# A change to a kernel

A Trainium2 kernel in raw Bass for eight cores. Each change is traced through the code before it is run; then its result is given, and at the end why.

## The inputs

From the reference program:

~~~python
D_MODEL = 1024
BATCH = 8
SEQ = 2048
DEPTH = 4
DEC_BATCH = 128
DEC_SEQ = 4
N_MIXERS = 3
N_A = (DEPTH + 2) // 3
N_B = (DEPTH + 1) // 3
N_C = DEPTH // 3
EPS = 1e-6
CHUNK = 128
D_SGU = D_MODEL
HEADS_A = 8
HD_A = D_SGU // HEADS_A
D_RNN = D_MODEL
HEADS_B = 16
HD_B = D_RNN // HEADS_B
CONV_W = 4
LRU_C = 8.0
D_S5 = D_MODEL
GROUP_C = 16
G_C = D_S5 // GROUP_C
P_C = 64
D_FF = 4 * D_MODEL
def setup_inputs(seed: int = 0) -> dict:
    key = jax.random.key(seed)
    ks = list(jax.random.split(key, 40))
    f32 = jnp.float32
    def nrm(idx, shape, scale):
        return jax.random.normal(ks[idx], shape, f32) * scale
    u_lam = jax.random.uniform(ks[20], (N_B, D_RNN), f32, minval=0.9, maxval=0.999)
    s_lam = u_lam ** (1.0 / LRU_C)
    lam = jnp.log(s_lam) - jnp.log1p(-s_lam)
    lam_im = jnp.broadcast_to(jnp.pi * jnp.arange(P_C, dtype=f32), (N_C, G_C, P_C)) + nrm(25, (N_C, G_C, P_C), 0.01)
    log_dt = jax.random.uniform(ks[26], (N_C, G_C), f32, minval=math.log(1e-3), maxval=math.log(1e-1))
    return {
        'x_prompt': nrm(0, (BATCH, SEQ, D_MODEL), 1.0),
        'x_sample': nrm(1, (DEC_BATCH, DEC_SEQ, D_MODEL), 1.0),
        'state_rglru_conv': nrm(2, (N_B, DEC_BATCH, CONV_W - 1, D_RNN), 1.0),
        'state_rglru_h': nrm(3, (N_B, DEC_BATCH, D_RNN), 0.5),
        'state_s5_re': nrm(4, (N_C, DEC_BATCH, G_C, P_C), 0.5),
        'state_s5_im': nrm(5, (N_C, DEC_BATCH, G_C, P_C), 0.5),
        'norm_mix': 1.0 + nrm(6, (DEPTH, D_MODEL), 0.01),
        'norm_ffn': 1.0 + nrm(7, (DEPTH, D_MODEL), 0.01),
        'norm_f': 1.0 + nrm(8, (D_MODEL,), 0.01),
        'w_ff1': nrm(9, (DEPTH, D_MODEL, D_FF), D_MODEL ** -0.5),
        'w_ff2': nrm(10, (DEPTH, D_FF, D_MODEL), D_FF ** -0.5),
        'w_in_a': nrm(11, (N_A, D_MODEL, 2 * D_SGU), D_MODEL ** -0.5),
        'sgu_g': 1.0 + nrm(12, (N_A, D_SGU), 0.01),
        'w_s': nrm(13, (N_A, HEADS_A, CHUNK, CHUNK), CHUNK ** -0.5),
        'b_s': 1.0 + nrm(14, (N_A, HEADS_A, CHUNK), 0.01),
        'w_out_a': nrm(15, (N_A, D_SGU, D_MODEL), D_SGU ** -0.5),
        'w_in_b': nrm(16, (N_B, D_MODEL, 2 * D_RNN), D_MODEL ** -0.5),
        'conv_w': nrm(17, (N_B, CONV_W, D_RNN), CONV_W ** -0.5),
        'conv_b': nrm(18, (N_B, D_RNN), 0.01),
        'w_a': nrm(19, (N_B, HEADS_B, HD_B, HD_B), HD_B ** -0.5),
        'b_a': nrm(21, (N_B, D_RNN), 0.01),
        'w_x': nrm(22, (N_B, HEADS_B, HD_B, HD_B), HD_B ** -0.5),
        'b_x': nrm(23, (N_B, D_RNN), 0.01),
        'lam': lam,
        'w_out_b': nrm(24, (N_B, D_RNN, D_MODEL), D_RNN ** -0.5),
        'w_in_c': nrm(27, (N_C, D_MODEL, D_S5), D_MODEL ** -0.5),
        'lam_re': -0.5 + nrm(28, (N_C, G_C, P_C), 0.01),
        'lam_im': lam_im,
        'log_dt': log_dt,
        'b_re': nrm(29, (N_C, G_C, P_C, GROUP_C), (2.0 * GROUP_C) ** -0.5),
        'b_im': nrm(30, (N_C, G_C, P_C, GROUP_C), (2.0 * GROUP_C) ** -0.5),
        'c_re': nrm(31, (N_C, G_C, GROUP_C, P_C), (2.0 * P_C) ** -0.5),
        'c_im': nrm(32, (N_C, G_C, GROUP_C, P_C), (2.0 * P_C) ** -0.5),
        'd_skip': nrm(33, (N_C, D_S5), 0.5),
        'w_glu': nrm(34, (N_C, D_S5, 2 * D_MODEL), D_S5 ** -0.5),
    }
~~~

## The kernel

This version passes the check below. Parts that the changes do not touch are left out, as marked.

~~~python
import numpy as np
import concourse.bass as bass
import concourse.mybir as mybir
from concourse.bass_utils import run_bass_kernel_spmd
F32 = mybir.dt.float32
BF16 = mybir.dt.bfloat16
I32 = mybir.dt.int32
AF = mybir.ActivationFunctionType
ALU = mybir.AluOpType
AXX = mybir.AxisListType.X
NCORES = 8
D = 1024
# ... lines 13 to 17 left out
TILES = [(0, 512), (512, 512), (1024, 512), (1536, 512), (2048, 64)]
# ... lines 19 to 29 stand in the diff
for _s in STAGES:
    A0[_s], D0[_s], M0[_s] = _a, _d, _m
    _a, _d, _m = _a + JOBS[KIND[_s]][0], _d + JOBS[KIND[_s]][1], _m + JOBS[KIND[_s]][2]
# ... lines 33 to 38 stand in the diff
    return A0["ffn%d" % l] + (min(9 * t + 10, 45) if q == 0 else 45 + 40 * (q - 1) + 8 * t + 8) + between
# ... lines 40 to 43 left out
    for i, st in enumerate(STEPS):
# ... lines 45 to 59 left out
    before = A0["mix1"] + norms + 4 * k
    half = 2 if k < RG else 1
    return before + half if what == "x" else before + 2 * half
def build():
    nc = bass.Bass("TRN2", target_bir_lowering=False)
    pe, act, dve, pool, sp = nc.tensor, nc.scalar, nc.vector, nc.gpsimd, nc.sync
    def din(name, shape):
        return nc.dram_tensor(name, list(shape), F32, kind="ExternalInput").ap()
    def dout(name, shape):
        return nc.dram_tensor(name, list(shape), F32, kind="ExternalOutput").ap()
    I = {}
    for nm, shp in [("xp", [NP, D]), ("xs", [NS, D]), ("st_conv", [NSEQ * 3, D]), ("st_h", [NSEQ, D]),
                    ("st_re", [NSEQ, 4096]), ("st_im", [NSEQ, 4096]),
                    ("norm_mix", [4, D]), ("norm_ffn", [4, D]), ("norm_f", [D]),
                    ("w_ff1", [4, D, 4 * D]), ("w_ff2", [4, 4 * D, D]),
                    ("w_in_a", [2, D, 2 * D]), ("sgu_g", [2, D]), ("w_s", [2, 8, 128, 128]), ("b_s", [2, 8, 128]),
                    ("w_out_a", [2, D, D]), ("w_in_b", [1, D, 2 * D]), ("conv_w", [1, 4, D]), ("conv_b", [1, D]),
# ... lines 77 to 82 left out
        I[nm] = din(nm, shp)
    O = {}
    for nm, shp in [("y_p", [NP, D]), ("y_s", [NS, D]), ("v_s", [2, NS, D]), ("conv_p", [3, D]), ("h_p", [D]),
                    ("conv_s", [NSEQ * 3, D]), ("h_s", [NSEQ, D]), ("sre_p", [4096]), ("sim_p", [4096]),
                    ("sre_s", [NSEQ, 4096]), ("sim_s", [NSEQ, 4096])]:
        O[nm] = dout(nm, shp)
    x = nc.alloc_sbuf_tensor("x", [128, 8, NT], F32)
    W_at = (nc.sbuf_base + 63) // 64 * 64
# ... lines 91 to 93 left out
    onesb = nc.alloc_sbuf_tensor("onesb", [128, 128], BF16)
    identb = nc.alloc_sbuf_tensor("identb", [128, 128], BF16)
# ... lines 96 to 105 stand in the diff
    rs = [nc.alloc_sbuf_tensor("rs%d" % i, [128, 512], F32) for i in range(2)]
    ps = nc.alloc_psum_tensor("ps", [128, 8, 512], F32)
    region = (nc.sbuf_base + 63) // 64 * 64
    class Layout:
        def __init__(self):
            self.at = region
        def __call__(self, name, shape, dt):
            size = 2 if dt == BF16 else 4
            t = nc.alloc_sbuf_tensor_at(name, list(shape), dt, offset=self.at)
            self.at += (int(np.prod(shape[1:])) * size + 63) // 64 * 64
            assert self.at <= nc.sbuf_usable_end, name
            return t
    sem = nc.alloc_semaphore
# ... lines 119 to 125 stand in the diff
    s_act, s_dve = sem("s_act"), sem("s_dve")
    NCONST = 13
    class Ring:
        def __init__(self, first, full, free, size=4):
            self.first, self.full, self.free, self.size, self.k = first, full, free, size, 0
        def fill(self, n=1):
            if self.k + n > self.size:
                pe.wait_ge(self.free, self.k + n - self.size)
            bank = self.first + self.k % self.size
            self.k += n
            return bank
        def take(self, eng, n=1):
            eng.wait_ge(self.full, self.k + n)
            bank = self.first + self.k % self.size
            self.k += n
            return bank
    class Steps:
# ... lines 143 to 150 left out
        def seq(self, ins):
            self(ins)
            self.wait()
    def small(eng, out, in_, s):
        with nc.allow_non_contiguous_dma(reason="small parameters"):
            eng.dma_start(out=out, in_=in_).then_inc(s, 16)
# ... lines 157 to 166 stand in the diff
    f_rl = [lay("rl%d" % i, [128, 512], F32) for i in range(2)]
    s_h = sem("s_h")
    lay = Layout()
# ... lines 170 to 187 left out
    CHUNKS = [(t, ch, min(TILES[t][1], 128)) for t in range(5) for ch in range(max(1, TILES[t][1] // 128))]
    lay = Layout()
# ... lines 190 to 201 left out
    r_a = lay("ra", [128, 2, 2, 512], F32)
    r_im = lay("im", [128, 2, 512], F32)
    r_xe = lay("xext", [128, 2, 528], F32)
# ... lines 205 to 211 stand in the diff
        half = 2 if k < RG else 1
# ... lines 213 to 253 left out
    lay = Layout()
# ... lines 255 to 293 left out
    def ktw(c, d):
# ... lines 295 to 302 stand in the diff
        if kind == 0:
            wblocks += [I["w_in_a"][j, :, 0:1024], I["w_in_a"][j, :, 1024:2048], I["w_out_a"][j]]
# ... lines 305 to 310 left out
    def block_read(k):
        l, i = divmod(k, 11)
        st = "mix%d" % l
        if i >= 3:
# ... lines 315 to 321 stand in the diff
    def w_ready(k):
        pe.wait_ge(s_w[k % 4], 32 * (k // 4 + 1))
        return W[:, k % 4]
    def pool_weights(first, last):
        for k in range(first, last):
            if k >= 4:
                s, v = block_read(k - 4)
                pool.wait_ge(s, v)
            if k == 25:
                pool.wait_ge(s_sp, 8)
                pool.wait_ge(a_full, s5_a("y", 7))
            src = wblocks[k].rearrange("(kc p) f -> p kc f", p=128)
# ... lines 334 to 341 stand in the diff
        pool.memset(onesf[:], 1.0).then_inc(s_const, 1)
        pool.memset(onesb[:], 1.0).then_inc(s_const, 1)
        pool.wait_ge(s_const, 2)
        pool.affine_select(ident[:], onesf[:], pattern=[[-1, 128]], compare_op=ALU.is_equal, fill=0.0, base=0,
                           channel_multiplier=1).then_inc(s_const, 1)
        pool.affine_select(tril[:], onesf[:], pattern=[[1, 128]], compare_op=ALU.is_ge, fill=0.0, base=0,
                           channel_multiplier=-1).then_inc(s_const, 1)
        pool.affine_select(mask[:], onesf[:, 0:8], pattern=[[-16, 8]], compare_op=ALU.is_ge, fill=0.0, base=0,
                           channel_multiplier=1).then_inc(s_const, 1)
        pool.wait_ge(s_const, 5)
        pool.affine_select(mask[:], mask[:], pattern=[[16, 8]], compare_op=ALU.is_ge, fill=0.0, base=15,
                           channel_multiplier=-1).then_inc(s_const, 1)
# ... lines 354 to 361 stand in the diff
        for wt, nm in [(r_Wa, "w_a"), (r_Wx, "w_x")]:
            srcv = I[nm][0].rearrange("(c h2) i j -> h2 i c j", h2=2)
            for h2 in range(2):
                with nc.allow_non_contiguous_dma(reason="block diagonal"):
                    pool.dma_start(out=wt[64 * h2:64 * h2 + 64, :, 64 * h2:64 * h2 + 64],
                                   in_=srcv[h2]).then_inc(s_rw, 16)
# ... lines 368 to 379 stand in the diff
        sp.wait_ge(s_gz, j + 1)
        for b_ in range(NSEQ):
            sp.dma_start(out=g_wS32[4 * b_:4 * b_ + 4, :, 4 * b_:4 * b_ + 4], in_=g_w4[:]).then_inc(s_gwS, 16)
        sp.wait_ge(s_vf, j + 1)
        sp.dma_start(out=O["v_s"][j], in_=g_vg[1][:64].rearrange("p g t -> p (g t)")).then_inc(s_vout, 16)
        sp.wait_ge(s_vout, 16 * (j + 1))
        sp.sem_inc(s_stage, 1)
    def sp_ffn(st):
        begin(sp, st)
        sp.sem_inc(s_stage, 1)
# ... lines 390 to 392 left out
        sp.dma_start(out=p_raw[:, 0, :], in_=I["lam_re"][0].rearrange("g p -> (g p)").rearrange("(k q) -> k q", q=128)).then_inc(s_pl, 16)
        sp.dma_start(out=p_raw[:, 1, :], in_=I["lam_im"][0].rearrange("g p -> (g p)").rearrange("(k q) -> k q", q=128)).then_inc(s_pl, 16)
        sp.dma_start(out=p_raw[:8, 3, :], in_=I["d_skip"][0].rearrange("(c p) -> c p", p=128)).then_inc(s_pl, 16)
# ... lines 396 to 420 left out
        sp.dma_start(out=r_stin[0][:48, :], in_=I["st_conv"][:, :]).then_inc(s_rst, 16)
        sp.dma_start(out=r_stin[1][:16, :], in_=I["st_h"][:, :]).then_inc(s_rst, 16)
# ... lines 423 to 428 left out
        sp.dma_start(out=O["conv_s"], in_=r_stin[0][:48, :]).then_inc(s_rdma, 16)
        sp.wait_ge(ry_free, rg_out(3, 7) + 4)
        sp.dma_start(out=O["h_s"], in_=r_stin[1][:16, :]).then_inc(s_rdma, 16)
        sp.wait_ge(s_rdma, 96)
        sp.sem_inc(s_stage, 1)
    def sp_s5():
        begin(sp, "mix2")
        sp.dma_start(out=c_sin[:], in_=I["st_re"][:, :]).then_inc(s_x0d, 16)
        sp.wait_ge(a_full, s5_a("x0", 0))
        sp.dma_start(out=c_sin[:], in_=I["st_im"][:, :]).then_inc(s_x0d, 16)
# ... lines 439 to 449 left out
        with nc.allow_non_contiguous_dma(reason="state out"):
            for ri, nm in enumerate(["sre_p", "sim_p"]):
                sp.dma_start(out=O[nm].rearrange("(k q) -> q k", q=128), in_=c_Xp[:, ri]).then_inc(s_sod, 16)
        for ri, nm in enumerate(["sre_s", "sim_s"]):
            sp.wait_ge(d_free, D0["mix2"] + (64 if ri == 0 else 80))
            sp.dma_start(out=O[nm], in_=c_so[:]).then_inc(s_sod, 16)
# ... lines 456 to 474 stand in the diff
        sp_prep(1)
        sp_s5()
        sp_ffn("ffn2")
# ... lines 478 to 490 stand in the diff
    def out_a(b):
        return A0["out"] + min(b // 4 + 2, 5) + b + 1
    def pe_program():
        A, Dr = Ring(0, a_full, a_free), Ring(4, d_full, d_free)
# ... lines 495 to 499 left out
        def turn(bank, col0, in_ap, rows, cols):
            return pe.transpose(ps[:cols, bank, col0:col0 + rows], in_ap, ident[:rows, :rows])
        def norm(m, n):
            pe.wait_ge(s_sq, m + 1)
            bk = A.fill()
            acc(ps[:, bk, :n], [(onesb[:, :], sq[:, c, :n]) for c in range(8)], a_full)
        def out_proj(n, Wo, yb, first=0, last=8):
# ... lines 507 to 523 stand in the diff
            for ri in range(2):
                ins = turn(bk, 128 * ri, p_cdup[:, ri].rearrange("p d q -> p (d q)"), 128, 128)
            ins.then_inc(d_full, 1)
# ... lines 527 to 546 left out
        def ffn(l):
# ... lines 548 to 582 left out
            pe.drain().then_inc(s_stage, 1)
        def sgu(l, j):
# ... lines 585 to 600 stand in the diff
                        a_full)
            def mix(t, ch):
# ... lines 603 to 609 stand in the diff
                pm = ps[:, bk:bk + 2, :].rearrange("p b f -> p (b f)")
# ... lines 611 to 614 left out
                ins.then_inc(d_full, 2)
# ... lines 616 to 621 stand in the diff
            pe.wait_ge(s_gw, 16 * (j + 1))
            for hh in range(2):
                bk = Dr.fill()
# ... lines 625 to 634 stand in the diff
# ... lines 635 to 640 left out
                if t < 3:
                    v(t + 1, 2)
                    v(t + 1, 3)
# ... lines 644 to 649 stand in the diff
        def rg():
            st, wb0 = "mix1", 11
# ... lines 652 to 833 left out
        def out():
# ... lines 835 to 838 left out
            for t in range(5):
# ... lines 840 to 843 left out
                rows = min(w, 128)
                for bi in range(max(1, w // 128)):
                    for R, hh in ((A, 0), (Dr, 1)):
                        bk = R.fill()
# ... lines 848 to 855 stand in the diff
        ffn(1)
# ... lines 857 to 863 left out
    def act_program():
        A = Ring(0, a_full, a_free)
        own = Steps(act, s_act)
# ... lines 867 to 871 left out
        def norm_sq(t0, n):
            act.activation(out=sq[:, :, :n], in_=x[:, :, t0:t0 + n], func=AF.Square).then_inc(s_sq, 1)
        def norm_rt(m, n):
# ... lines 875 to 878 left out
            act.activation(out=rs[m % 2][:, :n], in_=ps[:, bk, :n], func=AF.Ln, scale=1.0 / D,
# ... lines 880 to 893 stand in the diff
# ... lines 894 to 901 left out
        def ffn(l):
# ... lines 903 to 939 left out
            act.drain().then_inc(s_stage, 1)
        def sgu(l, j):
            st = "mix%d" % l
# ... lines 943 to 957 stand in the diff
                                       func=AF.Gelu).then_inc(a_free, 1)
                    act.wait_ge(a_free, A.k)
                    if i >= 4:
                        act.wait_ge(s_vb, 17 * j + i - 3)
                    act.activation(out=g_vb[ch][:cn, :], in_=vgf[i % 2][:cn, :], func=AF.Square,
                                   accum_out=g_ss[:cn, ch, 0:1]).then_inc(s_vsq, 1)
            def u(t):
# ... lines 965 to 968 left out
# ... lines 969 to 993 stand in the diff
                    return [(s, 2 * (k % 4) + s, slice(0, 512)) for s in range(2)]
                return [(0, c, slice(64 * c, 64 * c + 64)) for c in range(8)]
            def xext(k):
# ... lines 997 to 1002 left out
                else:
                    banks[k] = [A.take(act)]
                    xe = r_xe[:].rearrange("p s n -> p (s n)")[:, 0:896].rearrange("p (b j) -> p b j", j=7)
                    act.activation(out=xe[:, :, 3:7], in_=ps[:, banks[k][0], :].rearrange("p (b j) -> p b j", j=4), func=AF.Copy)
            def tap(k):
                if k >= 2:
# ... lines 1009 to 1015 stand in the diff
                for s in range(2 if k < RG else 1):
                    bk = A.take(act)
                    act.activation(out=r_gate[:, k % 2, s, :], in_=ps[:, bk, :], func=AF.Gelu).then_inc(a_free, 1)
            def tanhs(k):
                if k == 0:
                    act.wait_ge(s_pc, 5)
                for dst, col in ((r_a[:, k % 2], 1), (r_im, 2)):
                    if col == 2 and k > 0:
                        act.wait_ge(s_bx, k)
                    for s, c, cols in chunks(k):
# ... lines 1026 to 1032 stand in the diff
                n = 2 if k < RG else 1
                im = r_im[:, 0:n, :]
# ... lines 1035 to 1047 stand in the diff
            norm_rt(M0[st], 512)
# ... lines 1049 to 1131 left out
        def out():
# ... lines 1133 to 1136 left out
            for t in range(5):
# ... lines 1138 to 1141 left out
                rows = min(w, 128)
# ... lines 1143 to 1153 stand in the diff
        ffn(1)
# ... lines 1155 to 1159 left out
    def dve_program():
        Dr = Ring(4, d_full, d_free)
        own = Steps(dve, s_dve)
        seq = own.seq
# ... lines 1164 to 1169 left out
        def resid(t, first=0, last=8):
            t0, w = TILES[t]
            for oc in range(first, last):
                bk = Dr.take(dve)
# ... lines 1174 to 1184 stand in the diff
            own(dve.tensor_tensor(out, a, b, ALU.add))
# ... lines 1186 to 1406 left out
        def sgu(l, j):
# ... lines 1408 to 1410 left out
            vgf = [g_vg[0][:], g_wsn[:].rearrange("p g t -> p (g t)")]
# ... lines 1412 to 1417 stand in the diff
                dve.wait_ge(s_vsq, 17 * j + i + 1)
                dve.tensor_scalar(g_ss[:cn, ch, 1:2], g_ss[:cn, ch, 0:1], 1.0 / D, EPS, ALU.mult, ALU.add).then_inc(s_ms, 1)
            def v(t, ch):
                i, cn = index[t, ch], min(TILES[t][1], 128)
                dve.wait_ge(s_pw, 17 * j + i + 1)
                if t == 4:
                    dve.scalar_tensor_tensor(vgf[1][:cn, :], vgf[0][:cn, :], g_ss[:cn, ch, 2:3], g_sgg[:cn, :], ALU.mult,
                                             ALU.mult).then_inc(s_vf, 1)
                dve.scalar_tensor_tensor(g_vb[ch][:cn, :], vgf[i % 2][:cn, :], g_ss[:cn, ch, 2:3], g_sgg[:cn, :], ALU.mult,
                                         ALU.mult).then_inc(s_vb, 1)
            def y(t, ch):
# ... lines 1429 to 1435 left out
                else:
                    ins = dve.tensor_tensor(g_tmp[:, :, :cn].rearrange("p g (b t) -> p g b t", t=4),
                                            pm.rearrange("p g (b t) -> p g b t", t=4),
# ... lines 1439 to 1455 stand in the diff
                v(0, ch)
            norm_t(1)
            dve.wait_ge(s_gwS, 256 * (j + 1))
# ... lines 1459 to 1464 stand in the diff
                mean(t + 1, 0)
# ... lines 1466 to 1473 left out
                resid(t, 0, 4)
# ... lines 1475 to 1480 stand in the diff
            y(3, 2)
# ... lines 1482 to 1487 left out
        def rg():
# ... lines 1489 to 1495 left out
            TT, STT = dve.tensor_tensor, dve.scalar_tensor_tensor
# ... lines 1497 to 1501 left out
            def sums(t, first, last):
                t0, w = TILES[t]
                for oc in range(first, last):
                    bk = Y.take(dve)
# ... lines 1506 to 1516 stand in the diff
                    if k >= 1:
# ... lines 1518 to 1520 left out
                    dve.wait_ge(a_free, rg_a("x", k))
                    own(dve.tensor_copy(r_halo[:, c:c + 2, :], r_xe[:, :, 512:515]))
                    for j in range(3):
                        for s in range(2):
# ... lines 1525 to 1531 stand in the diff
                    dve.wait_ge(s_xcb, k)
                    own(dve.tensor_copy(xe[:, :, 0:3], r_halo_s[:].rearrange("p c (b j) -> p (c b) j", j=3)))
                    own.wait()
                    dve.wait_ge(a_free, rg_a("x", k))
                    dve.tensor_copy(r_convs_o[:].rearrange("p c (b j) -> p (c b) j", j=3), xe[:, :, 4:7]).then_inc(s_co, 1)
                    for j in range(3):
                        if j > 0:
                            own.wait(own.n - 7)
                        for c in range(8):
# ... lines 1541 to 1547 stand in the diff
                    dve.wait_ge(ri_full, rg_ri("i", k - 1))
                dve.tensor_copy(dst, src).then_inc(s_xcb, 1)
            def gated_input(k):
                n = 2 if k < RG else 1
                xc, im = r_xc[:, k % 2, 0:n, :], r_im[:, 0:n, :]
# ... lines 1553 to 1595 left out
            def states_out(si, rows):
                for hh in range(2):
                    bk = Y.take(dve)
# ... lines 1599 to 1605 stand in the diff
                gated_input(k)
# ... lines 1607 to 1629 left out
        def s5():
            st = "mix2"
            begin(dve, st)
            TT = dve.tensor_tensor
# ... lines 1634 to 1724 left out
        def out():
# ... lines 1726 to 1733 left out
            for t in range(5):
# ... lines 1735 to 1737 left out
                rows = min(w, 128)
# ... lines 1739 to 1749 stand in the diff
        ffn(1)
# ... lines 1751 to 1769 left out
    for nm in ["norm_mix", "norm_ffn", "norm_f", "w_ff1", "w_ff2", "w_in_a", "sgu_g", "w_s", "b_s", "w_out_a",
               "w_in_b", "conv_w", "conv_b", "w_a", "b_a", "w_x", "b_x", "lam", "w_out_b", "w_in_c",
               "lam_re", "lam_im", "log_dt", "b_re", "b_im", "c_re", "c_im", "d_skip", "w_glu"]:
        shared[nm] = f(inputs[nm])
    xp = f(inputs["x_prompt"]); xs = f(inputs["x_sample"])
# ... lines 1775 to 1802 left out
~~~

## The check

Each version is built for the chip and then run in the instruction-level simulator with its race detector on. The run must end, and the outputs must be finite and agree with the reference within bounds. A version can fail by a data race, a semaphore race, a deadlock, NaN or inf, wrong values, a read of memory that it has not written, or a refusal by the build. The simulator fills memory that was never written with NaN and refuses most reads of bytes that still belong to an earlier tile.

## Change 1, to the kernel above

~~~diff
--- before.py
+++ after.py
@@ -19,11 +19,11 @@
 EL = 8
 NB = NP // EL
 NBS = NB + NSEQ
-STAGES = ["load", "mix0", "ffn0", "mix1", "ffn1", "mix2", "ffn2", "mix3", "ffn3", "out"]
-JOBS = {"load": (18, 16, 0), "sgu": (79, 76, 5), "ffn": (165, 160, 5), "prep": (174, 168, 5),
+STAGES = ["mix0", "ffn0", "mix1", "ffn1", "mix2", "ffn2", "mix3", "ffn3", "out"]
+JOBS = {"first": (98, 92, 5), "sgu": (79, 76, 5), "ffn": (165, 160, 5), "prep": (174, 168, 5),
         "rg": (71, 0, 5), "s5": (167, 88, 5),
         "out": (22, 17, 5)}
-KIND = {"load": "load", "mix0": "sgu", "mix1": "rg", "mix2": "s5", "mix3": "sgu", "out": "out",
+KIND = {"mix0": "first", "mix1": "rg", "mix2": "s5", "mix3": "sgu", "out": "out",
         "ffn0": "prep", "ffn1": "prep", "ffn2": "ffn", "ffn3": "ffn"}
 A0, D0, M0 = {}, {}, {}
 _a = _d = _m = 0
@@ -33,6 +33,10 @@
 A_END, D_END = _a, _d
 STAGE_NO = {s: i for i, s in enumerate(STAGES)}
 STEPS = [(3, 4), (5, 6), (8, 9), (10, 11)]
+def sgu_a(j, base, t):
+    return A0["mix%d" % (3 * j)] + base + ([9, 13, 19, 19, 19][t] if j == 0 else 0)
+def load_d(b):
+    return D0["mix0"] + [0, 2, 2, 18][b // 4] + b + 1
 def ff1_job(l, q, t):
     m = 5 * q + t
     between = (m >= 1) + 2 * sum(n2 + 2 <= m for n1, n2 in STEPS) if l < 2 else 0
@@ -96,10 +100,11 @@
     mask = nc.alloc_sbuf_tensor("mask", [128, 8], F32)
     tril = nc.alloc_sbuf_tensor("tril", [128, 128], F32)
     cst = nc.alloc_sbuf_tensor("cst", [128, 8], F32)
-    gmix = nc.alloc_sbuf_tensor("gmix", [128, 4, 8], F32)
-    gffn = nc.alloc_sbuf_tensor("gffn", [128, 4, 8], F32)
-    gfin = nc.alloc_sbuf_tensor("gfin", [128, 8], F32)
-    r_convw = nc.alloc_sbuf_tensor("convw", [128, 8, 4], F32)
+    gains = nc.alloc_sbuf_tensor("gains", [128, 72], F32)
+    gmix = gains[:, 0:32].rearrange("p (l c) -> p l c", l=4)
+    gffn = gains[:, 32:64].rearrange("p (l c) -> p l c", l=4)
+    gfin = gains[:, 64:72]
+    r_convw = nc.alloc_sbuf_tensor("convw", [128, 4, 8], F32)
     r_pc = nc.alloc_sbuf_tensor("pc", [128, 8, 8], F32)
     sq_at = (nc.sbuf_base + 63) // 64 * 64
     sq = nc.alloc_sbuf_tensor("sq", [128, 8, 512], BF16)
@@ -119,7 +124,7 @@
     a_full, a_free = sem("a_full"), sem("a_free")
     d_full, d_free = sem("d_full"), sem("d_free")
     s_const = sem("s_const")
-    s_gain = sem("s_gain")
+    s_par = sem("s_par")
     s_w = [sem("s_w%d" % i) for i in range(4)]
     s_stage = sem("s_stage")
     s_sq, s_rs, s_xn = sem("s_sq"), sem("s_rs"), sem("s_xn")
@@ -157,10 +162,12 @@
     def begin(eng, stage):
         if STAGE_NO[stage] > 0:
             eng.wait_ge(s_stage, 4 * STAGE_NO[stage])
-    lay = Layout()
-    xin = [lay("xin%d" % i, [128, 1024], F32) for i in range(6)]
-    s_xin = [sem("s_xin%d" % i) for i in range(6)]
-    BLOCKS = [(b, 128 if b < 16 else 64) for b in range(17)]
+    xin = [nc.alloc_sbuf_tensor_at("xin%d" % i, [128, 1024], F32, offset=W_at + 3 * 16384 + 4096 * i) for i in range(4)]
+    s_xin = [sem("s_xin%d" % i) for i in range(4)]
+    rows0 = nc.alloc_sbuf_tensor_at("rows0", [72, 128], F32, offset=sq_at)
+    rows1 = nc.alloc_sbuf_tensor_at("rows1", [64, 128], F32, offset=sq_at + 512)
+    def blocks(t):
+        return [(b, 128) for b in range(4 * t, 4 * t + 4)] if t < 4 else [(16, 64)]
     lay = Layout()
     f_xn = lay("xn_all", [128, 8, NT], BF16)
     f_hb = [lay("hb%d" % i, [128, 8, 512], BF16) for i in range(2)]
@@ -205,7 +212,7 @@
     r_xcb = lay("xcb", [128, 2, 512], BF16)
     r_stin = [nc.alloc_sbuf_tensor_at("stin%d" % i, [64, 1024], F32, offset=sq_at + 4096 * i) for i in range(2)]
     ri_full, ri_free, ry_full, ry_free = sem("ri_full"), sem("ri_free"), sem("ry_full"), sem("ry_free")
-    s_rp, s_rst, s_rw, s_rz = sem("s_rp"), sem("s_rst"), sem("s_rw"), sem("s_rz")
+    s_rst, s_rw, s_rz = sem("s_rst"), sem("s_rw"), sem("s_rz")
     s_pc, s_xcb, s_P, s_m, s_bx, s_yb = sem("s_pc"), sem("s_xcb"), sem("s_P"), sem("s_m"), sem("s_bx"), sem("s_yb")
     s_rdma, s_hx, s_co, s_ho = sem("s_rdma"), sem("s_hx"), sem("s_co"), sem("s_ho")
     def rg_ri(what, k):
@@ -295,8 +302,8 @@
         return c_wt[c % 2][:, 4096 + 128 * d:4096 + 128 * (d + 1)]
     lay = Layout()
     o_xf = [lay("xf%d" % i, [128, 8, 512], F32) for i in range(2)]
-    o_yo = [lay("yo%d" % i, [128, 1024], F32) for i in range(2)]
-    s_yo = [sem("s_yo%d" % i) for i in range(2)]
+    o_yo = [lay("yo%d" % i, [128, 1024], F32) for i in range(6)]
+    s_yo = [sem("s_yo%d" % i) for i in range(6)]
     wblocks = []
     for l in range(4):
         kind, j = l % 3, l // 3
@@ -315,7 +322,7 @@
             q, second = divmod(i - 3, 2)
             return (d_full, ff2_job(l, 5 * q + 4)) if second else (a_full, ff1_job(l, q, 4))
         if l % 3 == 0:
-            return [(a_full, A0[st] + 79), (a_full, A0[st] + 71), (d_full, D0[st] + 76)][i]
+            return [(a_full, sgu_a(l // 3, 79, 4)), (a_full, sgu_a(l // 3, 71, 4)), (d_full, D0[st] + (92 if l == 0 else 76))][i]
         if l % 3 == 1:
             return [(a_full, rg_a("gate", RG)), (a_full, rg_a("x", RG)), (ry_full, rg_out(4, 7))][i]
         return [(a_full, s5_a("u", 4)), (d_full, s5_gate(39)), (a_full, s5_a("gate", 39))][i]
@@ -334,8 +341,8 @@
             for hh in range(2):
                 pool.dma_start(out=W[:, k % 4, 4 * hh:4 * hh + 4, :],
                                in_=src[:, 4 * hh:4 * hh + 4, :]).then_inc(s_w[k % 4], 16)
-    def pool_sgu(j):
-        for i, (t, ch, cn) in enumerate(CHUNKS):
+    def pool_sgu(j, first=0, last=17):
+        for i, (t, ch, cn) in list(enumerate(CHUNKS))[first:last]:
             pool.wait_ge(s_ms, 17 * j + i + 1)
             pool.tensor_tensor(g_ss[:cn, ch, 2:3], g_ss[:cn, ch, 1:2], cst[:cn, 3:4], ALU.pow).then_inc(s_pw, 1)
     def pool_program():
@@ -354,8 +361,16 @@
         pool.tensor_copy(identb[:], ident[:]).then_inc(s_const, 1)
         for i, v in enumerate([EPS, 1.0, 0.0, -0.5, 1.0 + 2.0 ** -23, float(np.log(0.5))]):
             pool.memset(cst[:, i:i + 1], v).then_inc(s_const, 1)
-        pool_weights(0, 4)
-        pool_sgu(0)
+        pool_weights(1, 2)
+        pool.wait_ge(s_w[1], 32)
+        pool_weights(0, 1)
+        pool.wait_ge(s_w[0], 32)
+        pool_weights(2, 3)
+        pool_sgu(0, 0, 8)
+        pool.wait_ge(a_full, A0["mix0"] + 54)
+        pool.wait_ge(d_full, load_d(15))
+        pool_weights(3, 4)
+        pool_sgu(0, 8)
         pool_weights(4, 15)
         begin(pool, "mix1")
         pool.wait_ge(s_rz, 1)
@@ -368,12 +383,32 @@
         pool_weights(15, 37)
         pool_sgu(1)
         pool_weights(37, 44)
+    def load_block(b, rows):
+        if b >= 4:
+            sp.wait_ge(d_full, load_d(b - 4))
+        src = I["xp"][b * 128:(b + 1) * 128, :] if b < 16 else I["xs"][:, :]
+        sp.dma_start(out=xin[b % 4][:rows, :], in_=src).then_inc(s_xin[b % 4], 16)
     def sp_sgu(st, j):
         begin(sp, st)
+        if j == 0:
+            for b, rows in blocks(0):
+                load_block(b, rows)
+            for out, src in [(rows0[0:32, :], I["norm_mix"].rearrange("l (c p) -> (l c) p", p=128)),
+                             (rows0[32:64, :], I["norm_ffn"].rearrange("l (c p) -> (l c) p", p=128)),
+                             (rows0[64:72, :], I["norm_f"].rearrange("(c p) -> c p", p=128)),
+                             (rows1[0:32, :], I["conv_w"][0].rearrange("k (c p) -> (k c) p", p=128))]:
+                sp.dma_start(out=out, in_=src).then_inc(s_par, 16)
+            for i, nm in enumerate(["conv_b", "b_a", "b_x", "lam"]):
+                sp.dma_start(out=rows1[32 + 8 * i:40 + 8 * i, :],
+                             in_=I[nm][0].rearrange("(c p) -> c p", p=128)).then_inc(s_par, 16)
         small(sp, g_sgg[:], I["sgu_g"][j].partition_broadcast(128), s_gp)
         small(sp, g_bs[:].rearrange("p g t -> p (g t)"), I["b_s"][j].rearrange("g t -> (g t)").partition_broadcast(128),
               s_gp)
         sp.dma_start(out=g_wsn[:], in_=I["w_s"][j].rearrange("g t s -> t g s")).then_inc(s_gw, 16)
+        if j == 0:
+            for t in range(1, 5):
+                for b, rows in blocks(t):
+                    load_block(b, rows)
         for g_ in range(8):
             small(sp, g_w4[:, g_, :], I["w_s"][j, g_, 0:4, 0:4].rearrange("t s -> s t"), s_gw4)
         sp.wait_ge(s_gw4, 128 * (j + 1))
@@ -456,19 +491,6 @@
             sp.wait_ge(s_sod, 32 + 16 * (ri + 1))
         sp.sem_inc(s_stage, 1)
     def sp_program():
-        small(sp, gmix[:], I["norm_mix"].rearrange("l (c p) -> p l c", p=128), s_gain)
-        small(sp, gffn[:], I["norm_ffn"].rearrange("l (c p) -> p l c", p=128), s_gain)
-        small(sp, gfin[:], I["norm_f"].rearrange("(c p) -> p c", p=128), s_gain)
-        for k in range(4):
-            small(sp, r_convw[:, :, k], I["conv_w"][0, k].rearrange("(c p) -> p c", p=128), s_rp)
-        for idx, nm in enumerate(["conv_b", "b_a", "b_x", "lam"]):
-            small(sp, r_pc[:, :, idx], I[nm][0].rearrange("(c p) -> p c", p=128), s_rp)
-        for b, rows in BLOCKS:
-            if b >= 6:
-                sp.wait_ge(d_full, b - 5)
-            src = I["xp"][b * 128:(b + 1) * 128, :] if b < 16 else I["xs"][:, :]
-            sp.dma_start(out=xin[b % 6][:rows, :], in_=src).then_inc(s_xin[b % 6], 16)
-        sp.sem_inc(s_stage, 1)
         sp_sgu("mix0", 0)
         sp_prep(0)
         sp_rg()
@@ -478,13 +500,13 @@
         sp_sgu("mix3", 1)
         sp_ffn("ffn3")
         begin(sp, "out")
-        for b, rows in BLOCKS:
+        for b, rows in [(b, 128 if b < 16 else 64) for b in range(17)]:
             sp.wait_ge(a_free, out_a(b))
             sp.wait_ge(d_free, D0["out"] + b + 1)
             dst = O["y_p"][b * 128:(b + 1) * 128, :] if b < 16 else O["y_s"][:, :]
-            sp.dma_start(out=dst, in_=o_yo[b % 2][:rows, :]).then_inc(s_yo[b % 2], 16)
-        sp.wait_ge(s_yo[0], 16 * 9)
-        sp.wait_ge(s_yo[1], 16 * 8)
+            sp.dma_start(out=dst, in_=o_yo[b % 6][:rows, :]).then_inc(s_yo[b % 6], 16)
+        for i in range(6):
+            sp.wait_ge(s_yo[i], 16 * (3 if i < 5 else 2))
         sp.wait_ge(s_sod, 64)
         sp.wait_ge(s_rdma, 96)
         sp.wait_ge(s_vout, 32)
@@ -507,17 +529,22 @@
             for oc in range(first, last):
                 bk = Dr.fill()
                 acc(ps[:, bk, :n], [(Wo[:, fc, oc * 128:(oc + 1) * 128], yb[:, fc, :n]) for fc in range(8)], d_full)
-        def load():
-            pe.wait_ge(s_const, NCONST)
-            for b, rows in BLOCKS:
-                pe.wait_ge(s_xin[b % 6], 16 * (b // 6 + 1))
+        def load(t):
+            for b, rows in blocks(t):
+                pe.wait_ge(s_xin[b % 4], 16 * (b // 4 + 1))
                 for hh in range(2):
                     R = A if hh == 0 or b == 16 else Dr
                     bk = R.fill()
                     for j_ in range(4):
                         c = 4 * hh + j_
-                        ins = turn(bk, j_ * 128, xin[b % 6][:rows, c * 128:(c + 1) * 128], rows, 128)
+                        ins = turn(bk, j_ * 128, xin[b % 4][:rows, c * 128:(c + 1) * 128], rows, 128)
                     ins.then_inc(R.full, 1)
+                assert b == 16 or Dr.k == load_d(b)
+        def params():
+            pe.wait_ge(s_par, 128)
+            bk = A.fill()
+            turn(bk, 0, rows0[:], 72, 128)
+            turn(bk, 72, rows1[:], 64, 128).then_inc(a_full, 1)
         def prep_c(c):
             pe.wait_ge(s_pcd, 64 * (c + 1))
             bk = Dr.fill()
@@ -585,16 +612,17 @@
             st, wb0 = "mix%d" % l, 11 * l
             assert A.k == A0[st] and Dr.k == D0[st]
             begin(pe, st)
-            Wu, Wv = w_ready(wb0), w_ready(wb0 + 1)
             index = {(t, ch): i for i, (t, ch, cn) in enumerate(CHUNKS)}
             def v(t, ch):
                 cn, c0 = min(TILES[t][1], 128), ch * 128
+                Wv = w_ready(wb0 + 1)
                 for hf in range(2):
                     bk = A.fill()
                     acc(ps[:cn, bk, :], [(g_xn[t % 2][:, kc, c0:c0 + cn], Wv[:, kc, hf * 512:(hf + 1) * 512])
                                          for kc in range(8)], a_full)
             def u(t):
                 w = TILES[t][1]
+                Wu = w_ready(wb0)
                 for fc in range(8):
                     bk = A.fill()
                     acc(ps[:, bk, :w], [(Wu[:, kc, fc * 128:(fc + 1) * 128], g_xn[t % 2][:, kc, :w]) for kc in range(8)],
@@ -603,7 +631,7 @@
                 cn = min(TILES[t][1], 128)
                 pe.wait_ge(s_vb, 17 * j + index[t, ch] + 1)
                 if t == 0 and ch == 0:
-                    pe.wait_ge(d_free, D0[st] + 2)
+                    pe.wait_ge(d_free, D0[st] + (6 if j == 0 else 2))
                 if t == 4:
                     pe.wait_ge(s_wm, j + 1)
                 bk = Dr.fill(2)
@@ -616,6 +644,10 @@
             def out(t):
                 pe.wait_ge(s_y, 17 * j + min(4 * t + 4, 17))
                 out_proj(TILES[t][1], w_ready(wb0 + 2), g_xn[t % 2])
+            if j == 0:
+                pe.wait_ge(s_const, NCONST)
+                load(0)
+                params()
             norm(M0[st], 512)
             pe.wait_ge(s_xn, M0[st] + 1)
             v(0, 0)
@@ -625,10 +657,15 @@
                 for j_ in range(4):
                     ins = turn(bk, j_ * 128, g_wsn[:, 4 * hh + j_, :], 128, 128)
                 ins.then_inc(d_full, 1)
-            for ch in range(1, 4):
-                v(0, ch)
+            v(0, 1)
+            if j == 0:
+                load(1)
+            v(0, 2)
+            v(0, 3)
             norm(M0[st] + 1, 512)
             u(0)
+            if j == 0:
+                load(2)
             for t in range(4):
                 mix(t, 0)
                 mix(t, 1)
@@ -644,6 +681,9 @@
                     norm(M0[st] + t + 2, TILES[t + 2][1])
                 out(t)
                 u(t + 1)
+                if j == 0 and t == 0:
+                    load(3)
+                    load(4)
             mix(4, 0)
             out(4)
             pe.drain().then_inc(s_stage, 1)
@@ -848,8 +888,6 @@
                         for j_ in range(4):
                             ins = turn(bk, j_ * 128, o_xf[t % 2][:, 4 * hh + j_, bi * 128:bi * 128 + rows], 128, rows)
                         ins.then_inc(R.full, 1)
-        load()
-        pe.drain().then_inc(s_stage, 1)
         sgu(0, 0)
         ffn(0)
         rg()
@@ -880,14 +918,19 @@
                            bias=cst[:, 0:1]).then_inc(a_free, 1)
             act.wait_ge(a_free, A.k)
             act.activation(out=rs[m % 2][:, :n], in_=rs[m % 2][:, :n], func=AF.Exp, scale=-0.5).then_inc(s_rs, 1)
-        def load():
-            act.wait_ge(s_const, NCONST)
-            for b, rows in BLOCKS:
+        def load(t):
+            for b, rows in blocks(t):
                 for hh in (0, 1) if b == 16 else (0,):
                     bk = A.take(act)
                     pv_ = ps[:, bk, :].rearrange("p (j t) -> p j t", j=4)[:, :, :rows]
                     act.activation(out=x[:, 4 * hh:4 * hh + 4, b * 128:b * 128 + rows], in_=pv_,
                                    func=AF.Copy).then_inc(a_free, 1)
+        def params():
+            bk = A.take(act)
+            act.activation(out=gains[:], in_=ps[:, bk, 0:72], func=AF.Copy)
+            act.activation(out=r_convw[:].rearrange("p k c -> p (k c)"), in_=ps[:, bk, 72:104], func=AF.Copy)
+            act.activation(out=r_pc[:, 0:4, :].rearrange("p i c -> p (i c)"), in_=ps[:, bk, 104:136],
+                           func=AF.Copy).then_inc(a_free, 1)
         def prep_blocks(c):
             for ri in range(2):
                 bk = A.take(act)
@@ -943,15 +986,23 @@
             begin(act, st)
             vgf = [g_vg[0][:], g_wsn[:].rearrange("p g t -> p (g t)")]
             index = {(t, ch): i for i, (t, ch, cn) in enumerate(CHUNKS)}
+            def sq_of(t):
+                if j == 0:
+                    act.wait_ge(a_free, A.k)
+                    if t < 4:
+                        act.wait_ge(d_free, load_d(4 * t + 3))
+                norm_sq(*TILES[t])
             def v(t):
                 cn = min(TILES[t][1], 128)
                 table(GELU)
                 for ch in range(max(1, TILES[t][1] // 128)):
                     i = index[t, ch]
+                    if j == 0 and i == 2:
+                        load(1)
                     if i >= 2:
                         act.wait_ge(s_vb, 17 * j + i - 1)
                     elif i == 1:
-                        act.wait_ge(d_full, D0[st] + 2)
+                        act.wait_ge(d_full, D0[st] + (6 if j == 0 else 2))
                     for hf in range(2):
                         bk = A.take(act)
                         act.activation(out=vgf[i % 2][:cn, hf * 512:(hf + 1) * 512], in_=ps[:cn, bk, :],
@@ -969,25 +1020,37 @@
                 for fc in range(8):
                     bk = A.take(act)
                     act.activation(out=g_u[:, fc, :w], in_=ps[:, bk, :w], func=AF.Gelu).then_inc(a_free, 1)
-            norm_sq(*TILES[0])
+            if j == 0:
+                act.wait_ge(s_const, NCONST)
+                load(0)
+                params()
+            sq_of(0)
             norm_rt(M0[st], 512)
-            norm_sq(*TILES[1])
+            if j > 0:
+                sq_of(1)
             for t in range(5):
                 v(t)
+                if j == 0 and t == 0:
+                    sq_of(1)
                 if t < 4:
                     norm_rt(M0[st] + t + 1, TILES[t + 1][1])
-                if t < 3:
-                    norm_sq(*TILES[t + 2])
+                if j > 0 and t < 3:
+                    sq_of(t + 2)
                 u(t)
+                if j == 0 and t < 3:
+                    if t < 2:
+                        load(t + 2)
+                    if t == 1:
+                        load(4)
+                    sq_of(t + 2)
             act.drain().then_inc(s_stage, 1)
         def rg():
             st = "mix1"
             begin(act, st)
             RI = Ring(6, ri_full, ri_free, 2)
-            act.wait_ge(s_rp, 128)
             table(LNEXP)
-            own.seq(act.activation(out=r_pc[:, :, 6], in_=r_pc[:, :, 3], func=AF.Exp, scale=-1.0))
-            act.activation(out=r_pc[:, :, 4], in_=r_pc[:, :, 6], func=AF.Ln, bias=cst[:, 1:2]).then_inc(s_pc, 1)
+            own.seq(act.activation(out=r_pc[:, 6, :], in_=r_pc[:, 3, :], func=AF.Exp, scale=-1.0))
+            act.activation(out=r_pc[:, 4, :], in_=r_pc[:, 6, :], func=AF.Ln, bias=cst[:, 1:2]).then_inc(s_pc, 1)
             banks = {}
             def chunks(k):
                 if k < RG:
@@ -1009,7 +1072,7 @@
                     act.wait_ge(s_yb, k - 1)
                 for s, c, cols in chunks(k):
                     ins = act.activation(out=r_xc[:, k % 2, s, cols], in_=ps[:, banks[k][s], cols], func=AF.Identity,
-                                         scale=r_convw[:, c, 3:4], bias=r_pc[:, c, 0:1])
+                                         scale=r_convw[:, 3, c:c + 1], bias=r_pc[:, 0, c:c + 1])
                     if k < RG or c == 7:
                         ins.then_inc(a_free, 1)
             def gate(k):
@@ -1026,7 +1089,7 @@
                         if k < RG or c == 0:
                             bk = RI.take(act)
                         ins = act.activation(out=dst[:, s, cols], in_=ps[:, bk, cols], func=AF.Tanh, scale=0.5,
-                                             bias=r_pc[:, c, col:col + 1])
+                                             bias=r_pc[:, col, c:c + 1])
                         if k < RG or c == 7:
                             ins.then_inc(ri_free, 1)
             def exps(k):
@@ -1035,13 +1098,13 @@
                 act.wait_ge(s_P, k + 1)
                 act.wait_ge(ri_free, rg_ri("i", k))
                 for s, c, cols in chunks(k):
-                    own(act.activation(out=r_im[:, s, cols], in_=r_a[:, k % 2, s, cols], func=AF.Exp, scale=r_pc[:, c, 4:5],
-                                       bias=r_pc[:, c, 4:5]))
+                    own(act.activation(out=r_im[:, s, cols], in_=r_a[:, k % 2, s, cols], func=AF.Exp, scale=r_pc[:, 4, c:c + 1],
+                                       bias=r_pc[:, 4, c:c + 1]))
                 own.wait()
                 own(act.activation(out=im, in_=im, func=AF.Ln, scale=-1.0, bias=cst[:, 4:5]))
                 for s, c, cols in chunks(k):
                     a = r_a[:, k % 2, s, cols]
-                    ins = act.activation(out=a, in_=a, func=AF.Exp, scale=r_pc[:, c, 5:6], bias=r_pc[:, c, 5:6])
+                    ins = act.activation(out=a, in_=a, func=AF.Exp, scale=r_pc[:, 5, c:c + 1], bias=r_pc[:, 5, c:c + 1])
                 own.wait()
                 act.activation(out=im, in_=im, func=AF.Exp, scale=0.5, bias=cst[:, 5:6]).then_inc(s_m, 1)
             norm_sq(*TILES[0])
@@ -1143,11 +1206,9 @@
                 for bi in range(max(1, w // 128)):
                     b = 4 * t + bi
                     bk = A.take(act)
-                    if b >= 2:
-                        act.wait_ge(s_yo[b % 2], 16 * (b // 2))
-                    act.activation(out=o_yo[b % 2][:rows, 0:512], in_=ps[:rows, bk, :], func=AF.Copy).then_inc(a_free, 1)
-        load()
-        act.drain().then_inc(s_stage, 1)
+                    if b >= 6:
+                        act.wait_ge(s_yo[b % 6], 16 * (b // 6))
+                    act.activation(out=o_yo[b % 6][:rows, 0:512], in_=ps[:rows, bk, :], func=AF.Copy).then_inc(a_free, 1)
         sgu(0, 0)
         ffn(0)
         rg()
@@ -1174,11 +1235,10 @@
                 dve.tensor_tensor(x[:, oc, t0:t0 + w], ps[:, bk, :w], x[:, oc, t0:t0 + w], ALU.add).then_inc(d_free, 1)
         def four(bk):
             return ps[:, bk, :].rearrange("p (j t) -> p j t", j=4)
-        def load():
-            dve.wait_ge(s_const, NCONST)
-            for b, rows in BLOCKS[:16]:
+        def load(t):
+            for b, rows in blocks(t):
                 bk = Dr.take(dve)
-                dve.tensor_copy(x[:, 4:8, b * 128:b * 128 + rows], four(bk)[:, :, :rows]).then_inc(d_free, 1)
+                dve.tensor_copy(x[:, 4:8, b * 128:b * 128 + rows], four(bk)).then_inc(d_free, 1)
         def mul(out, a, b):
             own(dve.tensor_tensor(out, a, b, ALU.mult))
         def add(out, a, b):
@@ -1412,6 +1472,8 @@
             index = {(t, ch): i for i, (t, ch, cn) in enumerate(CHUNKS)}
             def norm_t(t):
                 t0, w = TILES[t]
+                if j == 0 and t < 4:
+                    dve.wait_ge(d_free, load_d(4 * t + 3))
                 norm(M0[st] + t, t0, w, gmix[:, l, :], g_xn[t % 2][:, :, :w])
             def mean(t, ch):
                 i, cn = index[t, ch], min(TILES[t][1], 128)
@@ -1439,17 +1501,21 @@
                                             g_bs[:, :, 0:4].unsqueeze(2).to_broadcast([128, 8, NSEQ, 4]), ALU.add)
                 ins.then_inc(d_free, 2)
                 if ch == 0:
-                    dve.wait_ge(a_free, A0[st] + (18 + 17 * t if t < 4 else 79))
+                    dve.wait_ge(a_free, sgu_a(j, 18 + 17 * t if t < 4 else 79, t))
                 dve.wait_ge(d_free, Dr.k)
                 dve.tensor_tensor(g_xn[t % 2][:, :, c0:c0 + cn], g_tmp[:, :, :cn], g_u[:, :, c0:c0 + cn],
                                   ALU.mult).then_inc(s_y, 1)
             if j == 0:
-                dve.wait_ge(s_gain, 48)
+                dve.wait_ge(s_const, NCONST)
+                load(0)
+                dve.wait_ge(a_free, A0[st] + 5)
             norm_t(0)
             for hh in range(2):
                 bk = Dr.take(dve)
                 dve.tensor_tensor(g_WmT[:, 4 * hh:4 * hh + 4, :], four(bk),
                                   tril[:, :].unsqueeze(1).to_broadcast([128, 4, 128]), ALU.mult).then_inc(d_free, 1)
+            if j == 0:
+                load(1)
             dve.wait_ge(s_gp, 32 * (j + 1))
             for ch in range(4):
                 mean(0, ch)
@@ -1459,6 +1525,8 @@
             dve.tensor_tensor(g_WmS[:], g_wS32[:], tril[:64, :64].unsqueeze(1).to_broadcast([64, 8, 64]),
                               ALU.mult).then_inc(s_wm, 1)
             dve.wait_ge(s_wm, j + 1)
+            if j == 0:
+                load(2)
             for t in range(3):
                 y(t, 0)
                 y(t, 1)
@@ -1475,6 +1543,8 @@
                 v(t + 1, 3)
                 resid(t, 4, 8)
                 norm_t(t + 2)
+                if j == 0 and t == 0:
+                    load(3)
             y(3, 0)
             y(3, 1)
             mean(4, 0)
@@ -1506,11 +1576,11 @@
                     TT(x[:, oc, t0:t0 + w], ps[:, bk, :w], x[:, oc, t0:t0 + w], ALU.add).then_inc(ry_free, 1)
             def params():
                 dve.wait_ge(s_pc, 1)
-                dve.tensor_scalar(r_pc[:, :, 5], r_pc[:, :, 4], -4.0, None, ALU.mult).then_inc(s_pc, 1)
+                dve.tensor_scalar(r_pc[:, 5, :], r_pc[:, 4, :], -4.0, None, ALU.mult).then_inc(s_pc, 1)
                 dve.wait_ge(s_pc, 2)
-                dve.tensor_scalar(r_pc[:, :, 4], r_pc[:, :, 4], -8.0, None, ALU.mult).then_inc(s_pc, 1)
-                dve.tensor_scalar(r_pc[:, :, 1], r_pc[:, :, 1], 0.5, None, ALU.mult).then_inc(s_pc, 1)
-                dve.tensor_scalar(r_pc[:, :, 2], r_pc[:, :, 2], 0.5, None, ALU.mult).then_inc(s_pc, 1)
+                dve.tensor_scalar(r_pc[:, 4, :], r_pc[:, 4, :], -8.0, None, ALU.mult).then_inc(s_pc, 1)
+                dve.tensor_scalar(r_pc[:, 1, :], r_pc[:, 1, :], 0.5, None, ALU.mult).then_inc(s_pc, 1)
+                dve.tensor_scalar(r_pc[:, 2, :], r_pc[:, 2, :], 0.5, None, ALU.mult).then_inc(s_pc, 1)
             def conv(k):
                 if k < RG:
                     c = 2 * (k % 4)
@@ -1525,7 +1595,7 @@
                             if j + s > 0:
                                 own.wait(own.n - 1)
                             xc = r_xc[:, k % 2, s, :]
-                            own(STT(xc, r_xe[:, s, j:j + 512], r_convw[:, c + s, j:j + 1], xc, ALU.mult, ALU.add))
+                            own(STT(xc, r_xe[:, s, j:j + 512], r_convw[:, j, c + s:c + s + 1], xc, ALU.mult, ALU.add))
                     src, dst = r_xc[:, k % 2], r_xcb[:]
                 else:
                     xe = r_xe[:].rearrange("p s n -> p (s n)")[:, 0:896].rearrange("p (b j) -> p b j", j=7)
@@ -1541,7 +1611,7 @@
                             if j > 0 and c > 0:
                                 own.wait(own.n - 7)
                             xc = r_xc[:, k % 2, 0, 64 * c:64 * c + 64].rearrange("p (b j) -> p b j", j=4)
-                            own(STT(xc, xe[:, 16 * c:16 * c + 16, j:j + 4], r_convw[:, c, j:j + 1], xc, ALU.mult, ALU.add))
+                            own(STT(xc, xe[:, 16 * c:16 * c + 16, j:j + 4], r_convw[:, j, c:c + 1], xc, ALU.mult, ALU.add))
                     src, dst = r_xc[:, k % 2, 0, :], r_xcb[:, 0, :]
                 own.wait()
                 if k >= 1:
@@ -1599,7 +1669,6 @@
                     dve.tensor_copy(r_stin[si][:rows, 512 * hh:512 * hh + 512], ps[:rows, bk, :]).then_inc(ry_free, 1)
             norm_t(0)
             params()
-            dve.wait_ge(s_rp, 128)
             conv(0)
             for k in range(RG):
                 t, q = divmod(k, 4)
@@ -1739,11 +1808,9 @@
                 for bi in range(max(1, w // 128)):
                     b = 4 * t + bi
                     bk = Dr.take(dve)
-                    if b >= 2:
-                        dve.wait_ge(s_yo[b % 2], 16 * (b // 2))
-                    dve.tensor_copy(o_yo[b % 2][:rows, 512:1024], ps[:rows, bk, :]).then_inc(d_free, 1)
-        load()
-        dve.drain().then_inc(s_stage, 1)
+                    if b >= 6:
+                        dve.wait_ge(s_yo[b % 6], 16 * (b // 6))
+                    dve.tensor_copy(o_yo[b % 6][:rows, 512:1024], ps[:rows, bk, :]).then_inc(d_free, 1)
         sgu(0, 0)
         ffn(0)
         rg()
~~~

### Trace

1. The diff, hunk by hunk.
   - STAGES loses `load`. Kind `first` is (98, 92, 5). `sgu_a` and `load_d` are new.
   - gmix, gffn and gfin become views of `gains`. convw and pc get transposed layouts.
   - `s_gain` becomes `s_par`, and `s_rp` goes.
   - `xin` becomes four buffers inside W slot 3. rows0 and rows1 lie over `sq`.
   - `o_yo` grows from 2 to 6 buffers, with six semaphores.
   - `block_read` uses the new counts.
   - Pool: weight order 1, 0, 2, then `pool_sgu(0, 0, 8)`, then slot 3.
   - SP: `load_block`, the parameter rows, and input blocks inside `sp_sgu`. The stand-alone load leaves `sp_program`.
   - PE, ACT, DVE: `load(t)` and `params()` are woven into `sgu(0, 0)`.
   - rg: the new index order of convw and pc.
   - out: `b % 6` in place of `b % 2`.

2. Job counts, A ring on PE for j = 0. load(0) gives 4, params 5, norm 6, v(0,0) 8, v(0,1) 10, load(1) 14, v(0,2) and v(0,3) 18, norm 19, u(0) 27, load(2) 31. Then come tile 1's v 39, norm 40, u(1) 48, load(3) 52, load(4) 54. `sgu_a(0, 18, 0)` = 27, and for t = 1 it is 35 + 13 = 48. Pool's `A0["mix0"] + 54` is the end of load(4). The last is 79 + 19 = 98, which agrees with JOBS.

3. D ring on PE. load(0) 4, the two mask transposes 6, load(1) 10, load(2) 14, four mixes of 2 give 22, out(0) 30, load(3) 34. `load_d(4)` = 2 + 5 = 7, `load_d(8)` = 11, `load_d(12)` = 18 + 13 = 31. The assert in `load` holds, and the constants agree.

4. Does ACT follow PE's A order? ACT runs load(0), params, norm_rt, v with `load(1)` at i == 2, norm_rt, u(0), load(2), v(1), norm_rt, u(1), load(3), load(4). This is the same order. `act.wait_ge(d_full, D0[st] + (6 if j == 0 else 2))` still follows the mask transposes that read `g_wsn`.

5. Are rows0 and rows1 safe over `sq`? rows0 takes 512 bytes per partition and rows1 the next 512, inside 8192. `sq_of(0)` waits `act.wait_ge(a_free, A.k)` with A.k = 5, and ACT's params took the bank only after PE's a_full. The reads precede the overwrite. Eight DMAs of 16 make 128, which is PE's `s_par` wait. The column ranges 0:72 and 72:136 match `gains`, 72:104 and 104:136.

6. Is xin in W slot 3 safe against the weights? Four buffers of 4096 bytes fill 16384. Pool waits for a_full 54 and d_full `load_d(15)` = 34 before `pool_weights(3, 4)`, after every transpose of xin. Reuse of a buffer waits `d_full` at `load_d(b - 4)`; PE's matmuls complete in program order (the Trainium skill, TensorE page), so the hh = 0 transposes are over as well.

7. Does x reach its readers in order? DVE waits a_free A0 + 5 and its own d_free 4 before `norm_t(0)`. ACT waits d_free `load_d(4t + 3)` before squaring. The new indices `r_pc[:, 5, :]` and `r_convw[:, j, c:c + 1]` match the (k c) row order of the DMAs.

8. Now SP's queue in `sp_sgu("mix0", 0)`. It issues blocks 0–3, the parameter rows, `g_sgg`, `g_bs` and `g_wsn`, then `for t in range(1, 5): for b, rows in blocks(t): load_block(b, rows)`. Only after all of these come the `g_w4` DMAs, the `s_gw4` wait, the `s_gz` wait, and the 16 DMAs that raise `s_gwS`. Can SP get through the blocks without needing anything that comes from `s_gwS`?
   - Blocks 4–7 wait d_full 1 to 4: load(0) gives them.
   - Blocks 8–11 wait 7 to 10: load(1).
   - Blocks 12–15 wait 11 to 14: load(2) on PE. Its last Dr fill has k = 14 and needs d_free 10, which DVE has after load(1).
   - Block 16 waits `load_d(12)` = 31: the first D job of PE's load(3).

9. What must happen before d_full 31? PE runs `for t in range(4): mix(t, 0) ...`, then out(0), u(1) and load(3). The first mix does `Dr.fill(2)` with k = 14, so it waits `d_free >= 16 - 4 = 12`. DVE raises d_free to 4 in load(0), 6 with the mask products, 10 in load(1). The next d_free increments are DVE's load(2).

10. Where is DVE's load(2)? DVE's order is mean and v for tile 0, `norm_t(1)`, `dve.wait_ge(s_gwS, 256 * (j + 1))`, the `g_WmS` product on `s_wm`, `dve.wait_ge(s_wm, j + 1)`, then `if j == 0: load(2)`. So d_free stays at 10 until s_gwS reaches 256.

11. Closing the ring of waits. DVE needs s_gwS 256. The only printed DMAs that raise it stand behind SP's `load_block(16, 64)`. SP is held at d_full 31. PE has brought d_full to 14 and is held at d_free 12, which DVE has not reached. Could another engine raise d_free or d_full here? ACT's load for b == 16 uses the A ring only, and ACT waits for `load_d(11)` = 14 in `sq_of(2)`. No printed line supplies the missing step. Each queue runs in order, so no schedule avoids it.

12. Did the earlier version have this wait cycle? Its `load` stage finished before `sp_sgu`, so `g_w4` was never behind blocks that depend on mix(0). The new position alone makes the dependency.

13. Remaining places, briefly. In out, buffer b % 6 waits `16 * (b // 6)`; buffers 0–4 get three stores and buffer 5 two, as the final waits say. Six buffers add 16 KiB to a layout that held two 16 KiB xf tiles and 8 KiB; the total of that region is small beside the others. Operands stay legal: transposes go to PSUM, ACT and DVE evacuate, Pool touches SBUF only.

14. Weighing. The counts, overlays and layouts examined hold up. The cycle SP (d_full 31) → PE (d_free 12) → DVE (s_gwS 256) → SP is certain on every schedule and is met during the first mixer stage, before any output exists. The forecast is a deadlock.

Verdict before the run: it deadlocks (chance of passing: 3 in 100).

### Result

The version deadlocked.

~~~text
DeadlockException: Deadlock detected!
simulate(): machine quiescent with 5 timeline(s) still parked — deadlock:
  Core 0: SP waits for PE, PE waits for DVE, DVE waits for SP.
  Core 0: SP is stuck at I-413 (EventSemaphore, just before kernel.py:390): d_full (Sem102) is 14 and must be >= 31. PE I-1068 (Matmult, kernel.py:641) would add 2, but comes 8 instructions after I-1060, where PE is stuck; 856 more instructions would add to it.
  Core 0: PE is stuck at I-1060 (EventSemaphore, just before kernel.py:641): d_free (Sem103) is 10 and must be >= 12. DVE I-24988 (TensorCopy, kernel.py:1241) would add 1, but comes 4 instructions after I-24984, where DVE is stuck; 860 more instructions would add to it.
  Core 0: DVE is stuck at I-24984 (EventSemaphore, just before kernel.py:1525): s_gwS (Sem124) is 0 and must be >= 256. SP I-425 (DMACopy, kernel.py:417) would add 16, but comes 12 instructions after I-413, where SP is stuck; 31 more instructions would add to it.
  Core 0: PL is stuck at I-182 (EventSemaphore, just before kernel.py:347): s_ms (Sem128) is 4 and must be >= 5. DVE I-25006 (TensorScalarPtr, kernel.py:1481) would add 1, but comes 22 instructions after I-24984, where DVE is stuck; 29 more instructions would add to it.
  Core 0: ACT is stuck at I-20492 (EventSemaphore, just before kernel.py:911): d_free (Sem103) is 10 and must be >= 14. DVE I-24988 (TensorCopy, kernel.py:1241) would add 1, but comes 4 instructions after I-24984, where DVE is stuck; 860 more instructions would add to it.
~~~

## Trying a fix

Steps 8 to 11 of the trace found this fault. In the message, SP holds at d_full 14 of 31 for block 16, PE at d_free 10 of 12 in the first mix, and DVE at s_gwS 0 of 256. Only block 16 must follow the s_gwS DMAs, yet precede the s_vf wait.

~~~diff
--- before.py
+++ after.py
@@ -407,5 +407,5 @@
         sp.dma_start(out=g_wsn[:], in_=I["w_s"][j].rearrange("g t s -> t g s")).then_inc(s_gw, 16)
         if j == 0:
-            for t in range(1, 5):
+            for t in range(1, 4):
                 for b, rows in blocks(t):
                     load_block(b, rows)
@@ -416,4 +416,6 @@
         for b_ in range(NSEQ):
             sp.dma_start(out=g_wS32[4 * b_:4 * b_ + 4, :, 4 * b_:4 * b_ + 4], in_=g_w4[:]).then_inc(s_gwS, 16)
+        if j == 0:
+            load_block(16, 64)
         sp.wait_ge(s_vf, j + 1)
         sp.dma_start(out=O["v_s"][j], in_=g_vg[1][:64].rearrange("p g t -> p (g t)")).then_inc(s_vout, 16)
~~~

Blocks 4 to 15 need d_full 14 at most, which PE reaches before the first mix. SP then feeds s_gwS, DVE runs load(2), and PE goes on to d_full 31 for block 16. Buffer order, s_xin[0] at 80 and Pool's a_full wait at 54 stay valid. The raiser of s_gz is not printed, but likely a DVE memset before load(0). Later stages, run for the first time, hold the remaining risk. Chance of passing: 85 in 100.

The patched version passed the check.

The run confirms that placing `load_block(16, 64)` after the `s_gwS` DMAs ends the deadlock, and that nothing behind it fails the check; the patched version was not run on a chip. The patch cures the fault. Block 16 now follows the `s_gw4` and `s_gz` waits, which adds no dependency: its own wait for d_full 31 already needs DVE past its `s_gwS` wait. That DVE likely raises `s_gz` by a memset before `load(0)` was a guess at left-out lines. `sp_sgu("mix3", 1)` loads no blocks, so nothing needs mending there.

## Why change 1 failed

The rule that decides the case is that SP issues in order: a DMA behind a wait in that queue cannot help to satisfy that wait. Block 16 waits for `load_d(12)`, which depends on DVE having passed its `s_gwS` wait. Before the change, the whole load stage stood before `sp_sgu`, so no mixer job had to raise an input block's count.

The rule comes from the code and message; the Trainium skill's hang page lists unsatisfiable semaphore waits as a cause of hangs. A chip would hang too (not run).

The trace in hindsight. The forecast of a deadlock was right. Steps 8 to 11 hold and decided it; the message prints the cycle they found, and ACT's wait for 14 as step 11 has it.

Three details need correction. Step 1 gives `params()` to DVE as well, while the diff weaves it into `sgu(0, 0)` on PE and ACT only. Step 8's last fill of `load(2)` is made at k = 13 and leaves k at 14; its wait is 13 + 1 - 4 = 10, as stated.

The third is step 13's "small beside the others", which does not hold against the printed `f_xn`, `f_hb` and `f_rl`: they take 33 + 16 + 4 = 53 KiB, and the output layout takes 32 + 24 = 56 KiB. The other layouts are partly left out. The patched version keeps the new overlays, layouts and six output buffers, so its pass settles those doubts for the check only.

To carry over. When loads with back-pressure waits are moved into an in-order queue shared with other DMAs, compute each wait's count and check whether reaching it depends, directly or through other engines, on a DMA issued later in that same queue.
